# A change to a kernel

A Trainium2 kernel in raw Bass. Each change is traced through the code before it is run; then its result is given, and at the end why.

## The inputs

From the reference program:

~~~python
D_MODEL = 1024
BATCH = 1
SEQ = 256
DEPTH = 2
D_FF = 2816
RET_HEADS = 4
RET_QK_DIM = 128
RET_V_DIM = 128
RET_CHUNK = 128
MLA_HEADS = 8
MLA_NOPE = 64
MLA_ROPE = 32
MLA_V = 64
Q_LORA = 256
KV_LORA = 128
Q_BLOCK = 128
ROPE_THETA = 10000.0
EPS = 1e-6
RET_Q_W = RET_HEADS * RET_QK_DIM
RET_V_W = RET_HEADS * RET_V_DIM
IN_SPLITS = [RET_Q_W, RET_Q_W, RET_V_W, RET_V_W, Q_LORA, KV_LORA, MLA_ROPE]
IN_WIDTH = sum(IN_SPLITS)
IN_OFFSETS = list(np.cumsum(IN_SPLITS)[:-1])
MIX_WIDTH = RET_HEADS * RET_V_DIM + MLA_HEADS * MLA_V
DEPTH_2 = 1
GRID_W = 64
ATTN_HEADS = 8
ATTN_KV_HEADS = 2
GQA_GROUP = ATTN_HEADS // ATTN_KV_HEADS
HEAD_DIM = 64
ROPE_AXIS_DIM = HEAD_DIM // 2
HGRN_HEADS = 4
HGRN_DK = 128
HGRN_DV = 128
HGRN_CHUNK = 32
HGRN_SCALE = HGRN_DK ** -0.5
N_GROUPS = 4
EXPERTS_PER_GROUP = 8
N_EXPERTS = N_GROUPS * EXPERTS_PER_GROUP
TOP_K = 2
D_EXPERT = 512
ATTN_Q_W = ATTN_HEADS * HEAD_DIM
ATTN_KV_W = ATTN_KV_HEADS * HEAD_DIM
HGRN_K_W = HGRN_HEADS * HGRN_DK
def setup_inputs(seed=0):
    out = dict(first_inputs(seed))
    for name, value in second_inputs(seed + 1).items():
        if name != "x":
            out[name + "_2"] = value
    return out
def setup_inputs(seed=0):
    import zlib
    import numpy as np
    out = dict(_drawn_inputs(seed))
    spreads = {}
    factors = {'ret_head_norm': 3.318,
     'q_lat_norm': 7.483,
     'kv_lat_norm': 6.282,
     'qn_nope': 5.081,
     'qn_rope': 8.0,
     'kn_nope': 8.0,
     'kn_rope': 8.0,
     'g_mix_2': 3.902,
     'q_norm_2': 8.0,
     'k_norm_2': 8.0,
     'hgrn_norm_2': 18.97,
     'lb_fwd_2': 3.49,
     'lb_bwd_2': 3.903,
     'b_router_group_2': 30.456,
     'b_router_expert_2': 64.0,
     'g_ffn_2': 8.0,
     'w_router_group_2': 3.465,
     'w_router_expert_2': 3.402,
     'w_exp_gate_2': 3.228,
     'w_exp_up_2': 3.019,
     'w_exp_down_2': 3.013}
    for name, (base, spread) in spreads.items():
        noise = np.random.default_rng([zlib.crc32(name.encode()), seed]).standard_normal(out[name].shape)
        drawn = base * np.exp(spread * noise) if base else spread * noise
        out[name] = __import__('jax').numpy.asarray(drawn.astype(out[name].dtype))
    for name, factor in factors.items():
        out[name] = (out[name] * factor).astype(out[name].dtype)
    return out
~~~

## The kernel

This version passes the check below. Parts that the changes do not touch are left out, as marked.

~~~python
import math
from contextlib import ExitStack
import numpy as np
import concourse.bass as bass
from concourse import mybir
ACT = mybir.ActivationFunctionType
ALU = mybir.AluOpType
F32 = mybir.dt.float32
F32R = mybir.dt.float32r
I32 = mybir.dt.int32
AX = mybir.AxisListType.X
P = 128
D = 1024
S = 256
T = S // P
KC = D // P
# ... lines 17 to 27 left out
QD = NOPE + ROPE
# ... lines 29 to 32 left out
GH, GD, GC = 4, 128, 32
# ... lines 34 to 38 left out
BS = 32
Q = P // BS
# ... lines 41 to 43 left out
RING = 3
KEPT = 30
NORMS = ("ffn1_norm", "mix_norm", "ffn2_norm", "ffn1_norm", "mix_norm", "ffn2_norm", "g_mix_2", "g_ffn_2")
def constants():
# ... lines 48 to 67 left out
    route = np.concatenate([np.broadcast_to(w, (P, w.shape[1])) for w in parts], axis=1).astype(np.float32)
    before = np.triu(np.ones((P, P)), 1)
# ... lines 70 to 75 left out
def program(nc, a, out, stages):
    with ExitStack() as ctx:
        def sb(name, shape, dt=F32):
            return ctx.enter_context(nc.sbuf_tensor(name, shape, dt))
# ... lines 80 to 83 left out
        def at(name, shape, kb, dt=F32):
            return nc.alloc_sbuf_tensor_at(name, shape, dt, offset=base + int(kb * KB))
# ... lines 86 to 90 left out
        hboth = at("hboth", [P, KC, 2, S], 112, F32R)
# ... lines 92 to 96 left out
        gcols = at("gcols", [P, len(NORMS), KC], 207)
# ... lines 98 to 122 left out
        qkT = [at(f"qkT{o}", [P, RH, S], kb) for o, kb in enumerate((170, 104))]
# ... lines 124 to 138 left out
        state = [[at(f"state{d}{s_}", [P, GH * GD], kb + 16 * d if s_ < 6 else 172 + 2 * d)
                  for s_, kb in enumerate((128, 130, 136, 138, 140, 142, 0))] for d in range(2)]
# ... lines 141 to 163 left out
        a_pT = [at(f"a_pT{j}", [P, AKV, 2 * S], kb) for j, kb in enumerate((176, 180, 184, 168))]
        gate = [at(f"gate{c}", [P, T, 512], kb) for c, kb in enumerate((160, 164, 132, 140))]
        yh = at("yh", [P, T, GH * GD], 144)
        h_sq = at("h_sq", [P, T, 512], 152)
        merged = [at(f"merged{c}", [P, T, 512], 148 + 8 * c) for c in range(2)]
        ident = at("ident", [P, P], 192)
        decay = at("decay", [P, RH, S], 192.5)
        causal = at("causal", [P, 3 * P], 196.5)
        cos_r = at("cos_r", [P, T, RD // 2], 198)
        sin_r = at("sin_r", [P, T, RD // 2], 198.5)
        cos_m = at("cos_m", [P, T, ROPE // 2], 199)
        sin_m = at("sin_m", [P, T, ROPE // 2], 199.125)
        g_ret = at("g_ret", [P, RH * RD], 199.25)
        g_lat = at("g_lat", [P, LAT], 201.25)
        g_q = at("g_q", [P, ROPE], 202.75)
        g_k = at("g_k", [P, ROPE], 203.125)
        small = at("small", [P, 6, 64], 203.5)
        gate_b = at("gate_b", [P, 2, S], 150)
        up_b = at("up_b", [P, 2, S], 152)
        gate_s = at("gate_s", [P, 2, S], 154)
# ... lines 184 to 190 stand in the diff
        pick = at("pick", [P, T, 2, NE], 120.5)
        both = at("both", [P, T, NE], 122)
        place = at("place", [P, T, 2, NE], 122.25)
        e8 = at("e8", [P, T, NE], 122.75)
        g4 = at("g4", [P, T, 6, NG], 123)
        x8 = at("x8", [P, T, 6, EG], 123.25)
        blocks = at("blocks", [P, 3, NE], 123.75)
        fcum = at("fcum", [P, NE + 1], 125)
        cum = at("cum", [P, NE + 1], 124.25, I32)
        one = at("one", [P, T, 12], 124.5)
        diag = at("diag", [P, 8, P], 194.75)
        y_sb = at("y_sb", [P, D // Q], 206)
        h_e = at("h_e", [P, KC, BS], 121)
        e_th = at("e_th", [P, FE // Q], 202.25)
        e_sg = at("e_sg", [P, FE // Q], 202.75)
        e_hid = at("e_hid", [P, FE // Q], 126)
        e_hidT = at("e_hidT", [P, FK, BS], 126.5)
        take = at("take", [P, T, BS], 125.75)
        logitsT = at("logitsT", [P, S], 127)
        hits = at("hits", [P, 2 * T, BS], 125.25)
        w_router = at("w_router", [P, KC, LOGITS], 200)
# ... lines 212 to 230 left out
        split_used = sem("split_used")
        x_loaded = sem("x_loaded")
        consts_loaded = sem("consts_loaded")
# ... lines 234 to 243 left out
        yt_ready = sem("yt_ready")
        yhi_ready = sem("yhi_ready")
        ylo_ready = sem("ylo_ready")
        mh_ready = sem("mh_ready")
# ... lines 248 to 257 left out
        x_ready = sem("x_ready")
# ... lines 259 to 268 left out
        y_ready = sem("y_ready")
# ... lines 270 to 295 left out
        merged_ready = sem("merged_ready")
# ... lines 297 to 338 left out
        ptr_ready = sem("ptr_ready")
# ... lines 340 to 353 left out
        gu_landed = [sem(f"gu_landed{e}") for e in range(RING)]
        gu_rest_landed = [sem(f"gu_rest_landed{e}") for e in range(RING)]
        gu_half_done = sem("gu_half_done")
        down_landed = [sem(f"down_landed{e}") for e in range(RING)]
        kept_landed = sem("kept_landed")
        kept_rest_landed = sem("kept_rest_landed")
# ... lines 360 to 372 left out
        OPEN = 1
# ... lines 374 to 376 left out
        for st in stages[:-1] if moe else stages:
            nb = {"ffn": BATCH_FFN, "mid": BATCH_MID, "mix2": BATCH_MIX2}[st[0]]
# ... lines 379 to 382 left out
        def ends_of(i):
            return sum(4 if p[0][0] == "ffn" else 3 for p in plan[:i])
        def batches(i):
            return {"ffn": BATCH_FFN, "mid": BATCH_MID, "mix2": BATCH_MIX2}[plan[i][0][0]]
# ... lines 387 to 392 left out
        def turned(i):
            return KC * i
        def kinds(kind):
            return sum(p[0][0] == kind for p in plan)
        def roots_by(i):
            return sum({"ffn": 1, "mid": MID_ROOTS, "mix2": 2}[p[0][0]] for p in plan[:i])
        def rcol_index(i):
            return sum(plan[k][0][0] != "mid" for k in range(i))
        def first4(m):
            return [m - 5, m - 4, m - 2, m - 1]
        def mid_pos(i, job, half):
            m, n = plan[i][2], 3 * batches(i)
            if job < 2:
                return first4(m)[2 * half + job]
            if (job, half) == (n - 1, 1):
                return m + 2 * n - 3
            return m + 2 * (job - 2) + half
# ... lines 410 to 414 left out
        def mid_jobs(l):
            w, uq, ukv, wo = a["w_in"], a["w_uq"], a["w_ukv"], a["w_o"]
            jobs = []
            def rows_of(c0, n):
                for k in range(2):
                    jobs.append((w[l, k * 512:(k + 1) * 512, c0:c0 + n].rearrange("(k p) n -> p k n", p=P), 2 * n))
            rows_of(2048, CB)
            rows_of(0, 512)
            for k in range(2):
                jobs.append((uq[l, k * P:(k + 1) * P, :], LAT))
            for k in range(2):
                jobs.append((ukv[l, :, k * 512:(k + 1) * 512], S))
            for c in range(1, 4):
                rows_of(c * 512, 512)
            for k in (2, 3, 0, 1):
                jobs.append((wo[l, k * S:(k + 1) * S, :].rearrange("(k p) (c n) -> p c k n", p=P, n=512), HALF))
            return jobs
        def mix2_jobs():
            w, wa, wh, wo = (a[n + "_2"] for n in ("w_in", "w_attn_branch", "w_hgrn_branch", "w_out"))
            jobs = []
            for c0, n in [(1280, 512), (1792, 512), (768, 512), (2304, 512), (0, 512), (2816, 512), (512, 256),
                          (3328, 512), (3840, 512), (4352, 512), (4864, 512)]:
                for k in range(2):
                    jobs.append((w[0, k * 512:(k + 1) * 512, c0:c0 + n].rearrange("(k p) n -> p k n", p=P), 2 * n))
            for ww in (wh, wa):
                for c in range(2):
                    jobs.append((ww[0, :, c * 512:(c + 1) * 512].rearrange("(k p) n -> p k n", p=P), HALF))
            for k in range(2):
                for c in range(2):
                    jobs.append((wo[0, k * 512:(k + 1) * 512, c * 512:(c + 1) * 512].rearrange("(k p) n -> p k n", p=P), HALF))
            return jobs
        def last_use(i, k):
            st, b, m = plan[i]
            if st[0] != "ffn":
                return [mid_pos(i, 3 * k + j, 1) + 1 for j in range(3)]
# ... lines 450 to 452 left out
        def landed_view(par, st, job, half):
# ... lines 454 to 458 left out
            n = (MID_HALF if st[0] == "mid" else MIX2_HALF)[job]
# ... lines 460 to 462 left out
        def slot_view(t, m, like):
            n = t[:, m % SLOTS, :]
            if len(like.shape) == 3:
                return n.rearrange("p (k f) -> p k f", f=like.shape[2])
            return n[:, 0:like.shape[1]]
# ... lines 468 to 471 left out
        def _(sp):
# ... lines 473 to 476 left out
            def load_constants():
                sp.dma_start(decay[:], a["decay"]).then_inc(consts_loaded, 16)
                sp.dma_start(causal[:], a["causal"]).then_inc(consts_loaded, 16)
            def ffn_batch(i, par, cols, wait):
                _, l, n = plan[i][0]
                wg, wu, wd = (a[f"ffn{n}_w_{w}"] for w in ("gate", "up", "down"))
                for j in range(3):
                    if wait is not None:
                        sp.wait_ge(lo_ready, wait[j])
                    if j < 2:
                        src = (wg, wu)[j][l, :, bass.ds(cols * 2 * P, 2 * P)].rearrange("(k p) f -> p k f", p=P)
                        dst = raw[:, par, j, :].rearrange("p (k f) -> p k f", f=2 * P)
                    else:
                        src = wd[l, bass.ds(cols * 2 * P, 2 * P), :].rearrange("(h p) n -> p h n", p=P)
                        dst = raw[:, par, j, :].rearrange("p (h n) -> p h n", n=D)
                    sp.dma_start(dst, src).then_inc(raw_landed[par][j], 16)
            def mid_batch(i, k, wait):
                par = (plan[i][1] + k) % 2
                for j in range(3):
                    if wait is not None:
                        sp.wait_ge(lo_ready, wait[j])
                    src, n = (mid_jobs(plan[i][0][1]) if plan[i][0][0] == "mid" else mix2_jobs())[3 * k + j]
                    dst = raw[:, par, j, 0:2 * n]
                    if len(src.shape) == 3:
                        dst = dst.rearrange("p (k n) -> p k n", n=src.shape[2])
                    if len(src.shape) == 4:
                        dst = dst.rearrange("p (c k n) -> p c k n", c=src.shape[1], n=src.shape[3])
                    sp.dma_start(dst, src).then_inc(raw_landed[par][j], 16)
            for i, (st, b, m) in enumerate(plan):
# ... lines 506 to 520 left out
            def gate_up(e, j, used):
                src = a["exp_gu"][bass.ds(e, 1), :, :].rearrange("e p n -> p (e n)")
                dst = expert_gu[j][:].rearrange("p k q n -> p (k q n)")
                n = KC * Q * P
                sp.wait_ge(gu_half_done, used)
                sp.dma_start(dst[:, 0:n], src[:, 0:n]).then_inc(gu_landed[j], 16)
                sp.wait_ge(gu_done, used)
                sp.dma_start(dst[:, n:2 * n], src[:, n:2 * n]).then_inc(gu_rest_landed[j], 16)
            def down(e, j, used):
                sp.wait_ge(ydown_done, used)
                src = a["exp_dn"][bass.ds(e, 1), :, :].rearrange("e p n -> p (e n)")
                sp.dma_start(expert_dn[j][:].rearrange("p k n -> p (k n)"), src).then_inc(down_landed[j], 16)
            if moe:
                last = len(plan) - 1
                st, b, m = plan[last]
                def piece(job):
                    n = 3 * ((b + job // 3) % 2) + job % 3
                    sp.wait_ge(lo_ready, mid_pos(last, job, 1) + 1)
                    t, name, o, done = (expert_gu[0], "exp_gu", n, gu_landed[0]) if n < 4 else (expert_dn[0], "exp_dn", n - 4, down_landed[0])
                    dst = t[:].rearrange("p k q n -> p (k q n)") if n < 4 else t[:].rearrange("p k n -> p (k n)")
                    c = slice(o * 2 * HALF, (o + 1) * 2 * HALF)
                    sp.dma_start(dst[:, c], a[name][0, :, c]).then_inc(
                        done if o == 0 else gu_rest_landed[0] if n == 2 else consts_loaded, 16)
# ... lines 544 to 580 stand in the diff
                        used = sp.value_load(cum[0:1, bass.ds(r * RING + (j + 1), 1)], min_val=1, max_val=MAXB)
                        gate_up(r * RING + (RING + j), j, used)
                        down(r * RING + (RING + j), j, used)
                used = sp.value_load(cum[0:1, KEPT - 2:KEPT - 1], min_val=1, max_val=MAXB)
                down(KEPT, 0, used)
                gate_up(KEPT + 1, 0, used)
                down(KEPT + 1, 1, sp.value_load(cum[0:1, KEPT - 1:KEPT], min_val=1, max_val=MAXB))
            for t in range(T):
                for h in range(2):
                    if not moe:
                        sp.wait_ge(x_ready, 4 * len(stages) - 2 * (T - 1 - t))
                    elif h == 0:
                        sp.wait_ge(x_ready, 4 * len(plan) + t + 1)
                    else:
                        sp.wait_ge(xn_ready, 2 * T + t + 1)
                    sp.dma_start(out[0, t * P:(t + 1) * P, h * 512:(h + 1) * 512],
                                 (xn if moe else x)[:, t, h * 512:(h + 1) * 512]).then_inc(stored, 16)
            sp.wait_ge(stored, 32 * T)
        @block.gpsimd
        def _(gp):
# ... lines 601 to 603 left out
            def rsqrt(w, y=r, c0=0):
                means[0] += 1
                gp.wait_ge(mean_ready, means[0])
                nc.gpsimd.tensor_tensor(y[:, 0:w], small[:, 1, c0:c0 + w], minus_half[:, 0:w], ALU.pow).then_inc(root_ready, 1)
# ... lines 608 to 612 left out
            for i, (st, b, m) in enumerate(plan):
                if st[0] == "mix2":
                    gp.wait_ge(x_ready, 4 * (i - 1))
                    for dst, src in [(axial[:], a["axial"]), (lb_in[:], a["lb_cols"]), (carry[:], a["carry"]), (reach[:], a["reach"]),
# ... lines 617 to 619 left out
                        gp.dma_start(dst, src).then_inc(m2_loaded, 16)
# ... lines 621 to 625 left out
                    for e in range(2):
                        weights = g_64[:, e, :].rearrange("p (o d s) -> p o d s", o=1, s=2)
                        for c, (o, k) in enumerate([(0, 0), (1, 1), (1, 0), (0, 1)]):
# ... lines 629 to 634 left out
                if st[0] == "mid":
                    if last_mid is not None:
                        gp.wait_ge(x_ready, 4 * last_mid + 4)
# ... lines 638 to 641 left out
                    for dst, src in [
# ... lines 643 to 645 left out
                    ]:
                        gp.dma_start(dst, src.broadcast_to([P, dst.shape[1]])).then_inc(mgain_loaded, 16)
                    for o, name in enumerate(("qn_nope", "kn_nope")):
# ... lines 649 to 652 left out
                    for o, turn in enumerate((cos_m, sin_m)):
# ... lines 654 to 677 left out
            if moe:
                gp.wait_ge(msc_ready, MH * kinds("mid") + 8)
                for dst, src in [
# ... lines 681 to 684 left out
                ]:
                    gp.dma_start(dst, src).then_inc(tables_loaded, 16)
                gp.wait_ge(yt_ready, 4)
# ... lines 688 to 690 left out
        def _(act):
            def split_hi(st, par, value, job, half, m, slot, inc=1):
                act.wait_ge(raw_landed[par][job % 3], value)
                if not (isinstance(m, int) and m < SLOTS):
                    act.wait_ge(split_used, OPEN + m - (SLOTS - 1))
                src = landed_view(par, st, job, half)
                nc.scalar.activation(slot_view(whi, slot, src), src, ACT.Copy).then_inc(hi_ready, inc)
            def norm_columns(i):
                if i == 0:
                    act.wait_ge(rest_loaded, 32)
                for k in range(KC):
# ... lines 702 to 704 left out
            def norm_square(i, t):
                act.wait_ge(x_ready, 4 * i + 2 * t - 2) if i else act.wait_ge(rest_loaded if t else x_loaded, 32)
# ... lines 707 to 711 left out
            def first_splits(i):
                st, b, m = plan[i]
                for o, (job, half) in enumerate([(0, 0), (1, 0), (0, 1), (1, 1)]):
                    split_hi(st, b % 2, batch_value(b, 0), job, half, first4(m)[o], first4(m)[o], 2 if o == 1 else 1)
            def ffn(i):
# ... lines 717 to 721 left out
                def window(c, o, r, last=False):
                    k = o // 2
                    act.wait_ge(split_used, OPEN + m - 4 + 3 * c)
# ... lines 725 to 727 left out
                    act.wait_ge(split_used, OPEN + m - 3 + 3 * c)
# ... lines 729 to 731 left out
                    for j in range(2):
                        split_hi(plan[i + 1][0] if last else st, (b + k + 1) % 2, batch_value(b + k + 1, r),
# ... lines 734 to 741 left out
                for o in (20, 21):
                    window(o, o, 0, last=True)
            def splitter(i):
                st, b, m = plan[i]
                done = [0]
                def splits(upto):
                    for o in range(done[0], upto + 1):
# ... lines 749 to 754 left out
                    done[0] = upto + 1
                return splits
            def mixer(i):
# ... lines 758 to 760 left out
                def product(job):
                    act.wait_ge(split_used, OPEN + mid_pos(i, job, 1) + 1)
                def turned_heads(o, t):
                    if o:
                        act.wait_ge(gkq_ready, 2 * z + 2)
                    for hh in range(2):
                        act.wait_ge(mtr_ready, 8 * z + 4 * o + 2 * t + hh + 1)
                        dst = (qfT, kfT)[o][0:QD, 4 * hh:4 * hh + 4, t * P:(t + 1) * P]
                        src = bank[(4, 6)[t] + hh][0:QD, :].rearrange("p (h c) -> p h c", c=P)
                        if o:
                            ins = nc.scalar.activation(dst, src, ACT.Identity, scale=gkq[0:QD, 2:3])
                        else:
                            ins = nc.scalar.activation(dst, src, ACT.Copy)
# ... lines 774 to 789 left out
                def turned_weights(j):
                    for g in range(2):
                        act.wait_ge(ptr_ready, 8 * z + 2 * j + g + 1)
# ... lines 793 to 873 left out
            def mixer2(i):
                st, b, m = plan[i]
                splits = splitter(i)
                def product(job):
                    act.wait_ge(split_used, OPEN + mid_pos(i, job, 1) + 1)
# ... lines 879 to 892 left out
                def factors(d):
# ... lines 894 to 899 left out
                    last = GC - 1 if d == 0 else 0
                    nc.scalar.activation(dec[:, d, :, :], g_l[d][:].rearrange("p h (n c) -> p h n c", c=GC)[:, :, :, last],
# ... lines 902 to 912 left out
                def weights(j):
                    act.wait_ge(negmax_ready, 4 * kinds("mid") + j + 1)
                    if j > 1:
                        act.wait_ge(ptr_ready, 8 * kinds("mid") + 2 * j - 2)
# ... lines 917 to 922 left out
                def turned_weights(j):
                    act.wait_ge(ptr_ready, 8 * kinds("mid") + 2 * j + 1)
                    nc.scalar.activation(a_pT[j][:, 0, :], bank[2 + 2 * (j % 2)][:], ACT.Copy).then_inc(apTa_ready, 1)
                def high(g, k0, k1, cols, src):
                    act.wait_ge(yt_ready, g + 1)
                    nc.scalar.activation(hhi[:, k0:k1, cols], src[:].rearrange("p (k c) -> p k c", k=k1 - k0), ACT.Copy).then_inc(yhi_ready, 1)
# ... lines 929 to 1023 left out
            def experts(i):
                n = turned(i)
                for t in range(T):
                    act.wait_ge(x_ready, 4 * i + 2 * t - 2)
# ... lines 1028 to 1055 left out
                with act.Fori(0, total) as k:
# ... lines 1057 to 1059 left out
                    nc.scalar.activation(y_sb[:], bank[5][:, 0:D // Q], ACT.Copy).then_inc(y_copied, 1)
                for t in range(T):
                    act.wait_ge(y_ready, ends_of(i) + 2 * t + 2)
# ... lines 1063 to 1070 left out
            for i, (st, b, m) in enumerate(plan):
# ... lines 1072 to 1080 left out
                {"ffn": ffn, "mid": mixer, "mix2": mixer2}[st[0]](i)
# ... lines 1082 to 1084 left out
        def _(dve):
# ... lines 1086 to 1097 left out
            def first_splits(i, part):
                st, b, m = plan[i]
                for o, (job, half) in list(enumerate([(0, 0), (1, 0), (0, 1), (1, 1)]))[part]:
# ... lines 1101 to 1120 left out
            def mean_eps(c0, c1, n):
                return nc.vector.tensor_scalar(small[:, 1, c0:c1], small[:, 0, c0:c1], 1.0 / n, EPS, ALU.mult, ALU.add)
            def norm_columns(i):
                if i == 0:
                    dve.wait_ge(rest_loaded, 32)
                for k in range(KC):
# ... lines 1127 to 1133 left out
            def norm_scale(i):
# ... lines 1135 to 1137 left out
                if plan[i][0][0] != "mid":
                    for t in range(T):
                        nc.vector.tensor_copy(rb[:, t, :], nr[:, 0, t:t + 1].broadcast_to([P, P])).then_inc(rb_ready, 1)
            def result(i, t, h):
                if i == len(plan):
                    dve.wait_ge(y_ready, ends_of(i) + 1)
                elif plan[i][0][0] == "ffn":
                    dve.wait_ge(y_ready, ends_of(i) + 2 * t + h + 1)
                elif (t, h) == (1, 0):
                    job, half = (17, 0) if plan[i][0][0] == "mid" else (28, 1)
                    dve.wait_ge(split_used, OPEN + mid_pos(i, job, half) + 1)
                else:
                    dve.wait_ge(y_ready, ends_of(i) + t + h + 1)
            def update_row(i, scale, t):
                for h in range(2):
                    result(i, t, h)
                    by = nr[:, scale, t:t + 1] if isinstance(scale, int) else scale
                    nc.vector.scalar_tensor_tensor(x[:, t, h * 512:(h + 1) * 512], Y[2 * t + h][:], by,
                                                   x[:, t, h * 512:(h + 1) * 512],
                                                   ALU.mult, ALU.add).then_inc(x_ready, 1)
# ... lines 1158 to 1160 left out
            def ffn(i):
# ... lines 1162 to 1165 left out
                def window(c, o, last=False):
# ... lines 1167 to 1185 left out
                    for j in range(2):
                        split_lo(plan[i + 1][0] if last else st, (b + k + 1) % 2, j, o % 2,
# ... lines 1188 to 1194 left out
                for o in (20, 21):
                    window(o, o, last=True)
                update_x(i, 1)
            def splitter(i):
                st, b, m = plan[i]
                done = [0]
                def splits(upto):
                    for o in range(done[0], upto + 1):
# ... lines 1203 to 1208 left out
                    done[0] = upto + 1
                return splits
            def sum_squares(c0, src, n):
                return nc.vector.tensor_reduce(small[:, 0, c0:c0 + n], src, AX, ALU.add)
            def mixer(i):
# ... lines 1214 to 1231 left out
                def per_head(c0, n):
                    return r[:, c0:c0 + n].rearrange("p (g o) -> p g o", o=1)
# ... lines 1234 to 1275 left out
                for t in range(T):
                    for o, (c0, c1) in enumerate([(0, S), (S, LAT)]):
                        nc.vector.scalar_tensor_tensor(latn[:, t, c0:c1], b4[:, t, c0:c1],
                                                       r[:, 2 * o + t:2 * o + t + 1], g_lat[:, c0:c1],
# ... lines 1280 to 1288 left out
                dve.wait_ge(split_used, OPEN + mid_pos(i, 3, 1) + 1)
# ... lines 1290 to 1336 left out
                dve.wait_ge(split_used, OPEN + mid_pos(i, 9, 1) + 1)
# ... lines 1338 to 1386 left out
            def mixer2(i):
# ... lines 1388 to 1391 left out
                def product(job):
                    dve.wait_ge(split_used, OPEN + mid_pos(i, job, 1) + 1)
# ... lines 1394 to 1417 left out
                def exponents(d):
                    mid = GC // 2 if d == 0 else GC // 2 - 1
                    nc.vector.tensor_tensor(chunks(g_f[d]), chunks(g_l[d]), column(g_l[d], mid), ALU.subtract).then_inc(t2_ready, 1)
                    link(nc.vector.tensor_tensor(g_z[d][:], g_z[d][:], g_l[d][:], ALU.add))
                    nc.vector.tensor_tensor(chunks(g_u[d]), chunks(g_z[d]), column(g_l[d], mid), ALU.subtract).then_inc(t2_ready, 1)
                def state_exponents(d):
                    last = GC - 1 if d == 0 else 0
                    dve.wait_ge(t2_ready, 3 * d + 2)
                    nc.vector.tensor_tensor(chunks(g_z[d]), column(g_l[d], last), chunks(g_z[d]), ALU.subtract).then_inc(t2_ready, 1)
                def weigh(d):
# ... lines 1428 to 1432 left out
                    for n, (h0, h1) in enumerate(halves(d)):
# ... lines 1434 to 1460 left out
                def largest(j):
                    c = slice(4 * j, 4 * j + 4)
                    for G in range(AKV):
                        dve.wait_ge(msc_ready, MH * kinds("mid") + 2 * j + G + 1)
# ... lines 1465 to 1469 left out
                def shares(j):
                    dve.wait_ge(exp_ready, 16 * kinds("mid") + 4 * j + 4)
# ... lines 1472 to 1477 left out
                def turned_weights(j):
                    dve.wait_ge(ptr_ready, 8 * kinds("mid") + 2 * j + 2)
                    nc.vector.tensor_copy(a_pT[j][:, 1, :], bank[3 + 2 * (j % 2)][:]).then_inc(apTd_ready, 1)
                def low(g, k0, k1, cols, src):
                    dve.wait_ge(yhi_ready, g + 1)
                    nc.vector.tensor_tensor(hlo[:, k0:k1, cols], src[:].rearrange("p (k c) -> p k c", k=k1 - k0),
                                            hhi[:, k0:k1, cols].bitcast(F32), ALU.subtract).then_inc(ylo_ready, 1)
# ... lines 1485 to 1543 left out
                dve.wait_ge(qtab_ready, 10 * kinds("mid") + 8)
# ... lines 1545 to 1594 left out
                for t in range(T):
                    nc.vector.scalar_tensor_tensor(merged[0][:, t, :], gate[2][:, t, :], 1.0, bank[6 + t][:],
                                                   ALU.add, ALU.mult).then_inc(mh_ready, 1)
# ... lines 1598 to 1602 left out
                for t in range(T):
                    nc.vector.scalar_tensor_tensor(merged[1][:, t, :], gate[3][:, t, :], 1.0, bank[t][:],
                                                   ALU.add, ALU.mult).then_inc(mh_ready, 1)
                for g in range(2):
                    low(2 + g, 2 * g, 2 * g + 2, slice(0, S), bank[2 + g])
                dve.wait_ge(mh_ready, 4)
                splits(48)
                for c in range(2):
                    product(24 + c)
                    for t in range(T):
                        link(nc.vector.scalar_tensor_tensor(h_sq[:, t, :], gate[c][:, t, :], 1.0, bank[4 + 2 * c + t][:], ALU.add, ALU.mult))
                        nc.vector.tensor_tensor(merged[c][:, t, :], merged[c][:, t, :], h_sq[:, t, :], ALU.add).then_inc(merged_ready, 1)
# ... lines 1615 to 1622 left out
                nc.vector.tensor_tensor(w_router[:], w_router[:], gcols[:, i + 1, :].rearrange("p (k o) -> p k o", o=1).broadcast_to([P, KC, LOGITS]),
# ... lines 1624 to 1626 left out
                for t in range(T):
                    update_row(i, 0.5, t)
                    if t == 0:
                        dve.wait_ge(x_ready, 4 * i + 2)
                        nc.vector.tensor_tensor(xn[:, 0, :], x[:, 0, :], gain[:], ALU.mult).then_inc(xn_ready, 1)
            def experts(i):
# ... lines 1633 to 1656 left out
                dve.wait_ge(x_ready, 4 * i)
# ... lines 1658 to 1722 left out
                def slots_to_columns(value_):
                    dve.wait_ge(gathered, value_)
                    V.transpose(h_e[:].rearrange("p k s -> p (k s)"), bank[6][:, 0:D // Q]).then_inc(he_ready, 1)
                slots_to_columns(1)
                for v, col in enumerate((2, 3)):
# ... lines 1728 to 1747 left out
                for t in range(T):
                    dve.wait_ge(y_ready, ends_of(i) + 2 * t + 1)
                    V.tensor_copy(xn[:, t, 0:512], Y[2 * t][:]).then_inc(x_ready, 1)
# ... lines 1751 to 1767 left out
            for i, (st, b, m) in enumerate(plan):
# ... lines 1769 to 1783 left out
                {"ffn": ffn, "mid": mixer, "mix2": mixer2}[st[0]](i)
# ... lines 1785 to 1787 left out
        def _(pe):
            def three(o, sh, sl, mh, ml, first, last, shared=False):
                nc.tensor.matmul(o, sh, mh, start=first, stop=False, skip_group_check=shared)
                nc.tensor.matmul(o, sh, ml, start=False, stop=False, skip_group_check=shared)
                return nc.tensor.matmul(o, sl, mh, start=False, stop=last, skip_group_check=shared)
# ... lines 1793 to 1795 left out
            def norm_columns(i):
                for g in range(2):
                    for t in range(T):
                        if i:
                            pe.wait_ge(x_ready, 4 * (i - 1) + 2 * t + g + 1)
# ... lines 1801 to 1813 left out
            def ffn(i):
# ... lines 1815 to 1820 left out
                def low_products(out_, wl, mm, used):
                    pe.wait_ge(lo_ready, mm + 1)
                    for k in range(KC):
                        ins = nc.tensor.matmul(out_[:, 0:S], wl[:, k, :], hhi[:, k, :], start=False, stop=k == KC - 1,
                                               skip_group_check=True)
                    ins.then_inc(split_used, used)
                def gate_up(o, mg, mu, sg_, su_, scale=False):
                    for e, (mm, slot) in enumerate([(mg, sg_), (mu, su_)]):
# ... lines 1829 to 1833 left out
                        for k in range(KC):
                            high_product(out_, wh, k)
                        low_products(out_, wl, mm, 1)
                def first_gate_up(mg, mu):
                    gate, up = ((G_[0], *parts(mg), mg, 1), (U_[0], *parts(mu), mu, 2))
                    for both in ([(gate,), (up,)] if i == 0 else [(gate, up)]):
                        for _, _, _, mm, _ in both:
                            pe.wait_ge(hi_ready, mm + 1)
                        for k in range(KC):
# ... lines 1843 to 1847 left out
                def down(c, o, mm, slot, first, last, used=1):
# ... lines 1849 to 1851 left out
                    for t in range(T):
                        for h in range(2):
                            ins = three(Y[2 * t + h][:], act_hi[:, o % 2, t * P:(t + 1) * P],
                                        act_lo[:, o % 2, t * P:(t + 1) * P],
                                        wh[:, h * 512:(h + 1) * 512], wl[:, h * 512:(h + 1) * 512], first, last)
                            if last:
                                ins.then_inc(y_ready, 1)
                    if not last:
                        ins.then_inc(split_used, used)
# ... lines 1861 to 1873 left out
            def mixer(i):
                st, b, m = plan[i]
                z = kind_index(i)
                def use(ins, job, half):
                    last = (job, half) == (3 * batches(i) - 1, 1)
                    ins.then_inc(y_ready if last else split_used, 2 if (job, half) == (1, 0) else 1)
                def split_parts(job, half, n):
                    mm = mid_pos(i, job, half)
                    pe.wait_ge(lo_ready, mm + 1)
                    return [w[:, mm % SLOTS, 0:2 * n].rearrange("p (k n) -> p k n", n=n) for w in (whi, wlo)]
                def linear(jobs, outs, n, part=slice(0, 4)):
                    every = [(0, 0), (1, 0), (0, 1), (1, 1)] if jobs[0] == 0 else [(j, h) for j in jobs for h in range(2)]
                    for e, (job, half) in list(enumerate(every))[part]:
                        wh, wl = split_parts(job, half, n)
                        for kk in range(2):
                            k = 4 * (job - jobs[0]) + 2 * half + kk
                            if jobs[0] == 0:
# ... lines 1891 to 1919 left out
                def turn_weights(j):
                    for g in range(2):
# ... lines 1922 to 1925 left out
                        ins.then_inc(ptr_ready, 1)
# ... lines 1927 to 1936 left out
                def out_columns(job, half, sh, sl, k0, first):
                    wh, wl = split_parts(job, half, 512)
                    for kk in range(2):
                        pe.wait_ge(ymlo_ready, 4 * z + k0 + kk + 1)
                        for t in range(T):
                            c = slice(t * P, (t + 1) * P)
                            ins = three(Y[2 * t + half][:], sh[:, k0 + kk, c], sl[:, k0 + kk, c], wh[:, kk, :], wl[:, kk, :],
# ... lines 1944 to 2038 left out
                for t in range(T):
                    c = slice(t * P, (t + 1) * P)
                    for job in (16, 17):
                        for half in range(2):
                            mm = mid_pos(i, job, half)
# ... lines 2044 to 2051 left out
                            elif job == 17:
                                ins.then_inc(y_ready, 1)
            def mixer2(i):
                st, b, m = plan[i]
                def use(ins, job, half):
                    last = (job, half) == (3 * batches(i) - 1, 1)
                    ins.then_inc(y_ready if last else split_used, 2 if (job, half) == (1, 0) else 1)
                def halves_of(jobs):
                    return [(0, 0), (1, 0), (0, 1), (1, 1)] if jobs[0] == 0 else [(j, h) for j in jobs for h in range(2)]
                def split_parts(job, half, n):
                    mm = mid_pos(i, job, half)
                    pe.wait_ge(lo_ready, mm + 1)
                    return [w[:, mm % SLOTS, 0:2 * n].rearrange("p (k n) -> p k n", n=n) for w in (whi, wlo)]
                def linear(jobs, outs, n, k0=0, part=slice(0, 4), shared=False, end=True):
                    every = halves_of(jobs)
                    for e, (job, half) in list(enumerate(every))[part]:
                        wh, wl = split_parts(job, half, n)
                        for kk in range(2):
                            k = k0 + 4 * (job - jobs[0]) + 2 * half + kk
# ... lines 2071 to 2076 left out
                def linear_columns(jobs, banks):
                    for e, (job, half) in enumerate(halves_of(jobs)):
                        wh, wl = split_parts(job, half, 512)
                        for kk in range(2):
                            k = 4 * (job - jobs[0]) + 2 * half + kk
                            if jobs[0] == 0:
# ... lines 2083 to 2088 left out
                        if jobs[0] == 0 and e == 2:
# ... lines 2090 to 2136 left out
                def turn_heads():
                    pe.wait_ge(aqk_ready, 2)
                    for g, parts in enumerate((((4, 0), (0, 1)), ((1, 0), (2, 1)), ((3, 0),))):
# ... lines 2140 to 2152 left out
                def turn_weights(j):
                    for G in range(AKV):
# ... lines 2155 to 2159 left out
                        ins.then_inc(ptr_ready, 1)
                def turn_rows(src, ready, value, banks, o=0):
                    for t in range(T):
# ... lines 2163 to 2165 left out
                        ins.then_inc(yt_ready, 1)
# ... lines 2167 to 2225 left out
                linear((22,), [bank[6 + t][:] for t in range(T)], 512, k0=4)
                turn_weights(2)
                linear((23,), [bank[t][:] for t in range(T)], 512, k0=4, part=slice(0, 1))
                turn_weights(3)
                linear((23,), [bank[t][:] for t in range(T)], 512, k0=4, part=slice(1, 2))
                pe.wait_ge(apTa_ready, 4)
                pe.wait_ge(apTd_ready, 4)
                for jj in range(2):
# ... lines 2234 to 2240 left out
                    ins.then_inc(yt_ready, 1)
# ... lines 2242 to 2244 left out
                pe.wait_ge(mh_ready, 2)
                linear((25,), [bank[6 + t][:] for t in range(T)], 512, part=slice(0, 1))
                turn_rows(merged[0], merged_ready, 1, bank[4:6])
                linear((25,), [bank[6 + t][:] for t in range(T)], 512, part=slice(1, 2))
                pe.wait_ge(mh_ready, 4)
                pe.wait_ge(ylo_ready, 6)
                linear((26,), (Y[0][:], Y[2][:]), 512, k0=4, end=False)
                turn_rows(merged[1], merged_ready, 3, bank[6:8])
                linear((27,), (Y[1][:], Y[3][:]), 512, k0=4, end=False)
                pe.wait_ge(ylo_ready, 8)
                for t in range(T):
                    for c in range(2):
                        for half in range(2):
                            mm = mid_pos(i, 28 + c, half)
# ... lines 2259 to 2267 left out
                            elif half:
                                ins.then_inc(y_ready, 1)
            def experts(i):
                for t in range(T):
                    for h in range(2):
                        pe.wait_ge(x_ready, 4 * (i - 1) + 2 * t + h + 1)
# ... lines 2274 to 2277 left out
                for t in range(T):
# ... lines 2279 to 2283 left out
                    for k in range(KC):
                        ins = nc.tensor.matmul(bank[6 + t][0:LOGITS, 0:P], w_router[:, k, :], hcol[:, k, t * P:(t + 1) * P],
                                               start=k == 0, stop=k == KC - 1)
# ... lines 2287 to 2297 left out
                def scatter(part, last):
                    for t, q_ in (((0, 0), (0, 2), (1, 1), (1, 3)), ((0, 1), (0, 3), (1, 0), (1, 2)))[part]:
                        rows_ = slice(BS * q_, BS * (q_ + 1))
                        ins = nc.tensor.matmul(Y[2 * t + q_ // 2][:, (q_ % 2) * S:(q_ % 2 + 1) * S], give[rows_, t * P:(t + 1) * P],
                                               y_sb[rows_, :], start=False, stop=last, tile_position=(BS * q_, 0),
                                               skip_group_check=True)
                        if last:
                            ins.then_inc(y_ready, 1)
                    return ins
                before, ones = square[:, 0:P], square[:, P:2 * P]
                pe.wait_ge(picks_ready, 1)
                nc.tensor.matmul(bank[5][:, 0:NE], before, both[:, 0, :], start=True, stop=True)
                nc.tensor.matmul(bank[5][:, NE:2 * NE], ones, both[:, 0, :], start=True, stop=False)
                nc.tensor.matmul(bank[5][:, NE:2 * NE], before, both[:, 1, :], start=False, stop=True).then_inc(counts_done, 1)
                nc.tensor.matmul(bank[7][:, 0:NE], ones, both[:, 0, :], start=True, stop=False)
                nc.tensor.matmul(bank[7][:, 0:NE], ones, both[:, 1, :], start=False, stop=True).then_inc(counts_done, 1)
                def rows(o):
                    nc.tensor.matmul(bank[7][:], ones, diag[:, 4 - 4 * o:8 - 4 * o, :].rearrange("p v c -> p (v c)"),
                                     start=True, stop=True).then_inc(rows_done, 1)
                def gather():
                    for t in range(T):
                        for q_ in range(Q):
                            ins = nc.tensor.matmul(bank[6][BS * q_:BS * (q_ + 1), 0:D // Q], take[:, t, :],
                                                   xn[:, t, q_ * (D // Q):(q_ + 1) * (D // Q)], start=t == 0, stop=t == 1,
                                                   tile_position=(0, BS * q_))
                    ins.then_inc(gathered, 1)
# ... lines 2324 to 2330 stand in the diff
                    scatter(0, False).then_inc(half_given, 1)
                    pe.wait_ge(take_ready, k + 2)
                    gather()
                    pe.wait_ge(half_given, k + 1)
                    scatter(1, False).then_inc(given, 1)
# ... lines 2336 to 2343 stand in the diff
                    for c in range(KC):
                        if c == KC // 2:
                            ins.then_inc(gu_half_done, 1)
                            if between:
                                scatter_and_gather(k)
                            if first:
                                pe.wait_ge(expout_ready, 3)
                                pe.wait_ge(cum_ready, 1)
                                rows(0)
                            pe.wait_ge(*rest_has)
                        if first and c == KC - 2:
                            pe.wait_ge(diag_ready, 1)
                            pe.wait_ge(rows_ready, 1)
                            rows(1)
                        for q_ in range(Q):
                            ins = nc.tensor.matmul(bank[4][BS * q_:BS * (q_ + 1), 0:2 * P], h_e[:, c, :], gu(c, q_),
                                                   start=c == 0, stop=c == KC - 1, tile_position=(0, BS * q_))
                    ins.then_inc(gu_done, 1)
                    if not between:
                        scatter_and_gather(k)
                    if first:
                        pe.wait_ge(rows_ready, 2)
                    pe.wait_ge(down_landed[j], landed)
                    pe.wait_ge(ehid_ready, k + 1)
                    for c in range(FK):
                        for q_ in range(Q):
                            ins = nc.tensor.matmul(bank[5][BS * q_:BS * (q_ + 1), 0:D // Q], e_hidT[:, c, :],
                                                   expert_dn[j][:, c, q_ * (D // Q):(q_ + 1) * (D // Q)],
                                                   start=c == 0, stop=c == FK - 1, tile_position=(0, BS * q_))
                    ins.then_inc(ydown_done, 1)
# ... lines 2374 to 2380 stand in the diff
                    hi = pe.value_load(cum[0:1, bass.ds(e + 1, 1)], min_val=1, max_val=MAXB)
                    with pe.Fori(lo, hi) as k:
                        block_of(k, *of, j, (round_ + 1) * 16, between, first)
                pe.wait_ge(cum_ready, 1)
                for j in range(RING):
                    expert(j, j, 0, first=j == 0)
                with pe.Fori(1, NE // RING) as r:
                    for j in range(RING):
                        expert(r * RING + j, j, r)
                expert(KEPT, 0, KEPT // RING, between=True)
                expert(KEPT + 1, 1, KEPT // RING, between=True, gu_j=0)
                total = pe.value_load(cum[0:1, NE:NE + 1], min_val=NE, max_val=MAXB)
                pe.wait_ge(give_ready, total + 1)
                pe.wait_ge(y_copied, total + 1)
                scatter(0, False).then_inc(half_given, 1)
                pe.wait_ge(half_given, total + 1)
                scatter(1, True)
            pe.wait_ge(fills_ready, 1)
# ... lines 2399 to 2401 left out
            nc.tensor.transpose(bank[0][:, 0:P], ident[:], ident[:]).then_inc(split_used, OPEN)
            for i, (st, b, m) in enumerate(plan):
# ... lines 2404 to 2406 left out
                {"ffn": ffn, "mid": mixer, "mix2": mixer2}[st[0]](i)
            if moe:
                experts(len(plan))
STAGES = [st for l in range(DEPTH) for st in (("ffn", l, 1), ("mid", l), ("ffn", l, 2))] + [("mix2",), ("moe",)]
def kernel(**inputs):
# ... lines 2412 to 2419 left out
    gu = np.stack([w.reshape(NE, Q, KC, BS, Q, P).transpose(0, 1, 3, 2, 4, 5) for w in (gate, up)], axis=5)
    arrays["exp_gu"] = np.ascontiguousarray(gu.reshape(NE, P, 2 * KC * FE))
    arrays["exp_dn"] = np.ascontiguousarray(down.reshape(NE, Q, FK, BS, D).transpose(0, 1, 3, 2, 4).reshape(NE, P, FK * D))
    router = np.concatenate([group, expert], axis=1)
    arrays["router"] = np.ascontiguousarray(router.reshape(KC, P, LOGITS).transpose(1, 0, 2))
    norms = np.stack([np.asarray(inputs[n])[i // 3 if i < 6 else 0] for i, n in enumerate(NORMS)])
    heads = np.asarray(inputs["w_attn_branch_2"]).reshape(1, AKV, AH // AKV, AD, D)
    arrays["w_attn_branch_2"] = np.ascontiguousarray(heads.transpose(0, 2, 1, 3, 4).reshape(1, AH * AD, D))
    arrays["gcols"] = np.ascontiguousarray(norms.reshape(len(NORMS), KC, P).transpose(2, 0, 1))
    arrays.update(constants())
    nc = bacc.Bacc("TRN2", target_bir_lowering=False, num_devices=1)
    aps = {k: nc.dram_tensor(f"in_{k}", v.shape, mybir.dt.from_np(v.dtype), kind="ExternalInput").ap() for k, v in arrays.items()}
# ... lines 2432 to 2435 left out
~~~

## The check

Each version is built for the chip and then run in the instruction-level simulator with its race detector on. The run must end, and the outputs must be finite and agree with the reference within bounds. A version can fail by a data race, a semaphore race, a deadlock, NaN or inf, wrong values, a read of memory that it has not written, or a refusal by the build. The simulator fills memory that was never written with NaN and refuses most reads of bytes that still belong to an earlier tile. The race detector takes semaphore waits and drains, with what follows from them, as order. Queue order serves between TensorE's matmuls and transposes, except in the row-tile case below; on another engine it does not order a compute instruction's write after an earlier compute instruction's read, whatever the distance. It also counts as data races, when nothing orders them, two engines on one PSUM bank and 32-partition quadrant, reads included; two matmuls from different row tiles of one tiling mode into one bank and quadrant; and two Pool instructions in which different Q7 cores both read or both write the same 16 partitions, the cores being counted from each operand's start partition. A wait on an engine's compute instruction covers its earlier compute instructions. Most reads of SBUF or PSUM bytes last written under another tensor's name are refused, padding included.

## Change 1, to the kernel above

~~~diff
--- before.py
+++ after.py
@@ -184,7 +184,7 @@
         up_s = at("up_s", [P, 2, S], 156)
         expert_gu = [at(f"expert_gu{e}", [P, KC, Q, 2 * P], kb) for e, kb in enumerate((0, 48, 144))]
         expert_dn = [at(f"expert_dn{e}", [P, FK, D], kb + 32) for e, kb in enumerate((0, 48, 144))]
-        kept_gu = [at(f"kept_gu{n}", [P, w, Q, 2 * P], kb) for n, (w, kb) in enumerate([(4, 128), (2, 96), (2, 112)])]
+        kept_gu = [at(f"kept_gu{n}", [P, w, Q, 2 * P], kb) for n, (w, kb) in enumerate([(2, 128), (2, 136), (2, 96), (2, 112)])]
         hcol = at("hcol", [P, KC, S], 112)
         sink = at("sink", [P, D], 194.75)
         logits = at("logits", [P, T, LOGITS], 120)
@@ -544,37 +544,49 @@
                 def down_part(e, j):
                     src = a["exp_dn"][e:e + 1, :, :].rearrange("e p n -> p (e n)")
                     sp.dma_start(expert_dn[j][:].rearrange("p k n -> p (k n)"), src).then_inc(down_landed[j], 16)
-                def kept_part(n, c0, done):
-                    w = kept_gu[n].shape[1]
-                    c = slice(c0 * 2 * Q * P, (c0 + w) * 2 * Q * P)
+                def kept_part(n, done):
+                    c = slice(n * 4 * Q * P, (n + 1) * 4 * Q * P)
                     sp.dma_start(kept_gu[n][:].rearrange("p k q n -> p (k q n)"), a["exp_gu"][KEPT, :, c]).then_inc(done, 16)
-                def gate_up_part(e, j):
-                    src = a["exp_gu"][e:e + 1, :, :].rearrange("e p n -> p (e n)")
-                    dst = expert_gu[j][:].rearrange("p k q n -> p (k q n)")
-                    n = KC * Q * P
-                    for half, landed in enumerate((gu_landed, gu_rest_landed)):
-                        c = slice(half * n, (half + 1) * n)
-                        sp.dma_start(dst[:, c], src[:, c]).then_inc(landed[j], 16)
+                def gate_up_part(e, j, k0, k1, done):
+                    c = slice(k0 * 2 * Q * P, k1 * 2 * Q * P)
+                    sp.dma_start(expert_gu[j][:, k0:k1].rearrange("p k q n -> p (k q n)"), a["exp_gu"][e, :, c]).then_inc(done, 16)
                 jobs = 3 * batches(last)
+                sp.wait_ge(yt_ready, 2)
+                gate_up_part(2, 2, 0, 1, consts_loaded)
                 piece(jobs - 6)
+                sp.wait_ge(mh_ready, 2)
+                sp.wait_ge(ptr_ready, 8 * kinds("mid") + 6)
+                kept_part(0, kept_landed)
+                piece(jobs - 5)
+                sp.wait_ge(ptr_ready, 8 * kinds("mid") + 8)
+                sp.wait_ge(mh_ready, 4)
+                kept_part(1, kept_landed)
                 sp.wait_ge(yt_ready, 4)
                 down_part(2, 2)
-                sp.wait_ge(mh_ready, 4)
-                kept_part(0, 0, kept_landed)
-                for job in range(jobs - 5, jobs - 1):
-                    piece(job)
+                gate_up_part(2, 2, 6, 8, consts_loaded)
+                piece(jobs - 4)
+                sp.wait_ge(yt_ready, 6)
+                gate_up_part(2, 2, 1, 2, consts_loaded)
+                piece(jobs - 3)
+                sp.wait_ge(merged_ready, 4)
+                gate_up_part(2, 2, 4, 6, gu_rest_landed[2])
                 sp.wait_ge(yt_ready, 8)
-                gate_up_part(2, 2)
+                gate_up_part(2, 2, 2, 4, gu_landed[2])
+                sp.wait_ge(split_used, OPEN + mid_pos(last, jobs - 3, 0) + 1)
+                gate_up_part(1, 1, 0, 2, consts_loaded)
+                gate_up_part(1, 1, 6, 8, consts_loaded)
+                piece(jobs - 2)
                 piece(jobs - 1)
-                sp.wait_ge(x_ready, 4 * last + 4)
-                gate_up_part(1, 1)
+                sp.wait_ge(y_ready, ends_of(last + 1))
+                gate_up_part(1, 1, 2, 4, gu_landed[1])
+                gate_up_part(1, 1, 4, 6, gu_rest_landed[1])
                 down_part(1, 1)
                 sp.wait_ge(logits_done, 2)
-                kept_part(2, 6, kept_rest_landed)
+                kept_part(3, kept_rest_landed)
                 sp.wait_ge(squares_ready, 2 * (last + 1) + 2)
                 sp.wait_ge(xn_ready, T)
                 sp.wait_ge(logits_done, 4)
-                kept_part(1, 4, kept_rest_landed)
+                kept_part(2, kept_rest_landed)
                 sp.wait_ge(cum_ready, 1)
                 with sp.Fori(0, NE // RING - 1) as r:
                     for j in range(RING):
@@ -2324,7 +2336,7 @@
                 pe.wait_ge(take_ready, 1)
                 pe.wait_ge(xn_ready, 2 * T)
                 gather()
-                pe.wait_ge(consts_loaded, 32 + 16 * 3)
+                pe.wait_ge(consts_loaded, 32 + 16 * 8)
                 def scatter_and_gather(k):
                     pe.wait_ge(give_ready, k + 1)
                     pe.wait_ge(y_copied, k + 1)
@@ -2336,8 +2348,7 @@
                 def ring_gu(j):
                     return lambda c, q_: expert_gu[j][:, c, q_, :]
                 def kept_weights(c, q_):
-                    n = max(c // 2 - 1, 0)
-                    return kept_gu[n][:, c - (0, 4, 6)[n], q_, :]
+                    return kept_gu[c // 2][:, c % 2, q_, :]
                 def block_of(k, gu, gu_has, rest_has, j, landed, between, first=False):
                     pe.wait_ge(*gu_has)
                     pe.wait_ge(he_ready, k + 1)
@@ -2374,7 +2385,7 @@
                 def expert(e, j, round_, between=False, first=False, gu_j=None):
                     g = j if gu_j is None else gu_j
                     if isinstance(e, int) and e == KEPT:
-                        of = (kept_weights, (kept_landed, 16), (kept_rest_landed, 32))
+                        of = (kept_weights, (kept_landed, 32), (kept_rest_landed, 32))
                     else:
                         of = (ring_gu(g), (gu_landed[g], (round_ + 1) * 16), (gu_rest_landed[g], (round_ + 1) * 16))
                     lo = pe.value_load(cum[0:1, bass.ds(e, 1)], min_val=0, max_val=MAXB)
~~~

### Trace

1. The diff, hunk by hunk.
 - `kept_gu` becomes four 8 KB tiles at 128, 136, 96 and 112 KB, instead of a 16 KB tile and two of 8 KB.
 - `kept_part` derives its slice from `n`; `gate_up_part` takes `k0, k1, done`.
 - The prefetch on `sp` is reordered: five loads move to `consts_loaded`, and there are new waits on `yt_ready`, `mh_ready`, `ptr_ready`, `merged_ready`, `split_used` and `y_ready`. The wait `x_ready, 4 * last + 4` goes.
 - PE waits for `32 + 16 * 8` on `consts_loaded`.
 - `kept_weights` indexes `c // 2, c % 2`; `kept_landed` is awaited at 32.

2. Tiles and slices. One k of a gate/up tile is 4·256·4 = 4096 bytes. `kept_gu` therefore covers 128–136, 136–144, 96–104 and 112–120, the same bytes as before. The slice `n * 4 * Q * P` is 2048·n elements, two k's of 1024. For c = 0, 3, 7 `kept_weights` reads tile 0 index 0, tile 1 index 1, tile 3 index 1: chunks 0, 3, 7. Each name is written in full by its own DMA, so no stale name is read. Destination `expert_gu[j][:, k0:k1]` and source `a["exp_gu"][e, :, c]` both flatten to [128, (k1−k0)·1024]. Legal and matching.

3. Semaphore counts. `piece` goes over n = 0..5: n = 0 to `gu_landed[0]`, n = 2 to `gu_rest_landed[0]`, n = 4 to `down_landed[0]`, and n = 1, 3, 5 to `consts_loaded`. The new increments there are (2: 0–1), (2: 6–8), (2: 1–2), (1: 0–2), (1: 6–8), which is five. 32 + 16·(3+5) is exactly the full total, so no partial DMA completion can meet it. `gu_landed[1]`, `gu_rest_landed[1]`, `gu_landed[2]` and `gu_rest_landed[2]` each get one 16 in round 0, matching `(round_ + 1) * 16`. `kept_landed` gets two 16s and is awaited at 32; `kept_rest_landed` likewise. The Trainium skill's DMA page warns that two DMAs in flight on one semaphore can meet an intermediate value early; here each shared count is awaited at its full total. `piece` already added to `consts_loaded` during mix2, beside the 32 of the constants.

4. Coverage. Expert 2: 0–1, 6–8, 1–2, 4–6, 2–4 make all of 0..8. Expert 1: 0–2, 6–8, 2–4, 4–6 likewise. PE takes the `consts_loaded` wait before any `expert`, so the parts outside the two landing semaphores are present as well.

5. Does `gate_up_part(2, 2, 0, 1, ...)` overwrite a live tile? It writes 144–148, that is `yh`; `state[1][0..1]` lies there too, but earlier. `turn_rows` increments `yt_ready` once per t. Attention's `jj` loop gives two more, then merged[0] and merged[1] two each, consistent with `ylo_ready` 6 and 8 before jobs 26 and 28. Hence 2 means both rows of `yh` have been transposed. The call for `yh` is in left-out lines; `high`'s `g + 1` numbering fits. Closed by `yt_ready, 2`.

6. `kept_part(0)` at 128–136. `gate[2]` at 132–136 is read by the two merged[0] instructions, `mh_ready` 1 and 2. `state[0][0..1]` at 128–132 is earlier. The other tenant is presumably a softmax-weight buffer, declared in left-out lines: `weights(j)` waits, for j > 1, for `ptr_ready` 2j−2, so there are two alternating buffers. The even one is last turned at j = 2, count 6; the odd one at j = 3, count 8. Those are the two values awaited for tiles 0 and 1. `gate[3]` at 140–144 is read by `mh_ready` 3 and 4. PE's `turn_weights(3)` precedes the attention product, so the old `yt_ready, 4` was no tighter for these readers.

7. The rest of expert 2.
 - 6–8 is 168–176: `a_pT[3]` at 168–172 and the last states at 172–176. Attention's products are finished at `yt_ready` 4.
 - 1–2 is 148–152: `merged[0]`, transposed as counts 5 and 6, so 6 frees it.
 - 4–6 is 160–168: `gate[0]` and `gate[1]`. They are read for `h_sq`, each read followed on DVE by the add that raises `merged_ready`; four adds, so 4 covers all reads.
 - 2–4 is 152–160: `h_sq` and `merged[1]`. PE waits for `merged_ready` before transposing, and 8 ends the last transpose.
 `gate_b`, `up_b` and `gate_s`, on the same bytes, belong to the ffn stages.

8. Are slots 0 and 1 of the split weights free for `gate_up_part(1, 1, 0, 2)` and `(6, 8)`? SLOTS and the offsets of `whi` and `wlo` are left out. The 48 KB from 48 to 96 fits six 4 KB slots each, `whi` at 48 and `wlo` at 72, so the targets 48–56 and 72–80 are slots 0 and 1 of both. `first4` gives m−5 for the first position, so m starts at 5 and grows by 6 per batch: m mod 6 = 5. With 30 jobs, (26,1) is m+49, slot 0; (27,0) is m+50, slot 1. Later positions m+51..m+54 take slots 2, 3, 4, 5, and the last, m+57, takes slot 2. m+55 and m+56 would be the next stage's, and no further plan entry exists. The wait `mid_pos(last, 27, 0) + 1` thus fits exactly. Matmuls complete in program order by the skill's TensorE page, so the count implies the earlier reads.

9. Replacing `x_ready` by `y_ready, ends_of(last + 1)`. mix2 adds three counts, and the third is on the last matmul, t = 1, c = 1, half = 1. All weight slots have been read by then, so 56–72 and 80–96 are free. DVE's residual update reads PSUM and `x`, not these bytes. The later parts at 112 and 96 keep `logits_done`, `squares_ready` and `xn_ready`.

10. Can the earlier waits on `sp` stall a producer? All 30 mix2 jobs belong to batches issued by the plan loop before `piece` begins, and PE, ACT and DVE wait on nothing that `piece` or the kept parts raise until `experts`. The waits run in the order PE and DVE reach them: `yt` 2, `mh` 2, `ptr` 6 and 8, `mh` 4, `yt` 4, `yt` 6, `merged` 4, `yt` 8, `split_used`, `y_ready`. A moment out of order only delays SP. No cycle.

11. Weighing. Counts, coverage and indexing agree, and each early overwrite has a wait on the last printed reader. The riskiest new access is the write of slots 0 and 1 while PE still works on jobs 27 to 29; `OPEN + mid_pos(last, jobs - 3, 0) + 1` closes it under the six-slot reading. Remaining doubt is with tenants declared in left-out lines. The forecast is that the version passes.

Verdict before the run: it passes the check (chance of passing: 86 in 100).

### Result

The version passed the check. It also gave the right result on a Trainium2 chip.

## Why change 1 passed

A near version deadlocked:

~~~text
DeadlockException: Deadlock detected!
simulate(): machine quiescent with 8 timeline(s) still parked — deadlock:
  The program has branches, so an instruction said to be still to come may never run.
  Core 0: SP is stuck at I-713 (DMACopy, kernel.py:552): split_used (Sem108) is 397 and must be >= 400. Everything found on this core that adds to it has run; PE I-8837 (Matmult, kernel.py:1804) is the last in program order.
  Core 0: PE is stuck at I-9042 (RegisterAlu, just before kernel.py:2370): gu_landed1 (Sem232) is 0 and must be >= 16. SP I-713 (DMACopy, kernel.py:552) would add 16, but SP is stuck at it; 1 more instruction would add to it.
[cut]
~~~

From that version to this one:

~~~diff
--- before.py
+++ after.py
@@ -578,5 +578,5 @@
                 piece(jobs - 2)
                 piece(jobs - 1)
-                sp.wait_ge(split_used, OPEN + mid_pos(last, jobs - 1, 1) + 1)
+                sp.wait_ge(y_ready, ends_of(last + 1))
                 gate_up_part(1, 1, 2, 4, gu_landed[1])
                 gate_up_part(1, 1, 4, 6, gu_rest_landed[1])
~~~

The weakest spot is the second load group of expert 1, which overwrites split-weight slots that the final mix2 products still read. It needs a count that covers the last matmul and that can be reached.

In `mixer2`, `use` sends the last product, `(3 * batches(i) - 1, 1)`, to `y_ready` instead of `split_used`. The near version waited for `OPEN + mid_pos(last, jobs - 1, 1) + 1` on `split_used`. With jobs = 30, `mid_pos` returns m + 57, so the message's 400 gives m = 341. The highest position that counts on `split_used` is (29, 0) at m + 54, so the semaphore ends at 1 + 341 + 54 + 1 = 397. That is the value shown, and the message says everything that adds to it has run. SP stayed at its load, so `gu_landed1` stayed 0 and PE waited for 16.

The passing version waits for `y_ready, ends_of(last + 1)`. mix2 adds three `y_ready` counts, as `result` also expects, so the value is reached at the last product. PE matmuls complete in program order (Trainium skill, TensorE page), so the earlier reads are covered. The deciding rule, which semaphore the last product raises, comes from the code; the message confirms it.

The trace in hindsight. The forecast was right. Step 9 decided it: the third `y_ready` count of mix2 falls on the last matmul, so the wait is reachable and covers the reads. It did not state that `split_used` could never count that matmul; the near run shows this.

Step 8 rested on left-out lines for SLOTS and the places of `whi` and `wlo`, and on m starting at 5; m = 341 from the message agrees, since 341 mod 6 = 5. Step 6 guessed the softmax buffers, step 5 the `yh` call, and step 10 the batches issued earlier. The pass settles these for the simulated schedule, without confirming the guessed addresses.

To carry over. When a prefetch is moved to wait for the last use of a buffer, check which semaphore that very last use increments and the largest value the awaited semaphore can reach, because a final product may count elsewhere.
